# A change to a kernel

A Trainium2 kernel in raw Bass. Each change is traced through the code before it is run; then its result is given, and at the end why.

## The inputs

From the reference program:

~~~python
D_MODEL = 1024
BATCH = 1
SEQ = 512
DEPTH = 2
RET_HEADS = 4
RET_QK_DIM = D_MODEL // RET_HEADS
RET_V_DIM = 2 * RET_QK_DIM
RET_QK_W = RET_HEADS * RET_QK_DIM
RET_V_W = RET_HEADS * RET_V_DIM
RET_CHUNK = 128
ROPE_BASE = 10000.0
SB_HEADS = 16
SB_DIM = 64
SB_W = SB_HEADS * SB_DIM
SB_BLOCK = 128
D_FF = 4 * D_MODEL
N_MOD = 6
EPS = 1e-6
GN_EPS = 1e-5
IN_SPLITS = (RET_QK_W, RET_QK_W, RET_V_W, RET_V_W, SB_W, SB_W, SB_W, D_MODEL, D_MODEL)
IN_W = sum(IN_SPLITS)
kernel_name = "hybrid_retention_stickbreaking_gated_block"
_drawn_inputs = setup_inputs
def setup_inputs(seed: int = 0) -> dict:
    key = jax.random.key(seed)
    ks = jax.random.split(key, 16)
    f32 = jnp.float32
    def w(k, shape, fan_in):
        return jax.random.normal(k, shape, f32) * (fan_in ** -0.5)
    def gain(k, shape):
        return 1.0 + 0.02 * jax.random.normal(k, shape, f32)
    return {
        "x": jax.random.normal(ks[0], (BATCH, SEQ, D_MODEL), f32),
        "c": jax.random.normal(ks[1], (BATCH, D_MODEL), f32),
        "norm_mix_g": gain(ks[2], (DEPTH, D_MODEL)),
        "w_in": w(ks[3], (DEPTH, D_MODEL, IN_W), D_MODEL),
        "w_ret_out": w(ks[4], (DEPTH, RET_V_W, D_MODEL), RET_V_W),
        "w_sb_out": w(ks[5], (DEPTH, SB_W, D_MODEL), SB_W),
        "w_mix_out": w(ks[6], (DEPTH, D_MODEL, D_MODEL), D_MODEL),
        "norm_mlp_g": gain(ks[7], (DEPTH, D_MODEL)),
        "w_up": w(ks[8], (DEPTH, D_MODEL, D_FF), D_MODEL),
        "w_down": w(ks[9], (DEPTH, D_FF, D_MODEL), D_FF),
        "w_ada": w(ks[10], (DEPTH, D_MODEL, N_MOD * D_MODEL), D_MODEL),
        "b_ada": 0.02 * jax.random.normal(ks[11], (DEPTH, N_MOD * D_MODEL), f32),
        "final_g": gain(ks[12], (D_MODEL,)),
    }
def setup_inputs(seed=0):
    import zlib
    import numpy as np
    out = dict(_drawn_inputs(seed))
    spreads = {}
    factors = {'norm_mix_g': 3.283, 'norm_mlp_g': 2.876, 'final_g': 2.878}
    for name, (base, spread) in spreads.items():
        noise = np.random.default_rng([zlib.crc32(name.encode()), seed]).standard_normal(out[name].shape)
        drawn = base * np.exp(spread * noise) if base else spread * noise
        out[name] = __import__('jax').numpy.asarray(drawn.astype(out[name].dtype))
    for name, factor in factors.items():
        out[name] = (out[name] * factor).astype(out[name].dtype)
    return out
~~~

## The kernel

This version passes the check below. Parts that the changes do not touch are left out, as marked.

~~~python
import math
from contextlib import ExitStack
import numpy as np
import concourse.bass as bass
from concourse import mybir
P = 128
D = 1024
SEQ = 512
DEPTH = 2
KT = D // P
TB = SEQ // P
UNIT = 256
IN_W = 11264
RET_HEADS, RET_QK, RET_V = 4, 256, 512
SB_HEADS, SB_DIM = 16, 64
# ... lines 16 to 52 left out
HALF = SEQ // 2
HALVES = (slice(0, HALF), slice(HALF, SEQ))
# ... lines 55 to 64 left out
PAIRS = KT // 2
T1, T2, T3, T4 = range(4)
# ... lines 67 to 71 left out
    layer, at = divmod(2 * pair + unit, LAYER_UNITS)
# ... lines 73 to 82 left out
        self.eng, self.sem, self.base, self.count = eng, sem, 0, 0
# ... lines 84 to 91 left out
def hybrid_trunk(nc, x, c, norm_mix_g, w_in, w_ret_out, w_sb_out, w_mix_out, norm_mlp_g,
# ... lines 93 to 98 left out
    with ctx:
        def sb(name, shape, dt=f32):
            return ctx.enter_context(nc.sbuf_tensor(name, shape, dt))
        def sem(name):
            return ctx.enter_context(nc.semaphore(name))
# ... lines 104 to 107 left out
        y_hi = sb("y_hi", [P, KT, SEQ], f32r)
        y_lo = sb("y_lo", [P, KT, SEQ], f32r)
        first_y = nc.alloc_sbuf_tensor_at("first_y", [P, 2, KT, SEQ], f32, offset=y_base)
        ya_base = nc.sbuf_base
        ya = sb("ya", [P, KT, SEQ])
# ... lines 113 to 126 left out
        t_hi = nc.alloc_sbuf_tensor_at("t_hi", [P, 4, PAIRS, HALF], f32r, offset=slab_base)
        t_lo = nc.alloc_sbuf_tensor_at("t_lo", [P, 4, PAIRS, HALF], f32r, offset=work_base + 4 * 2048)
        wx_hi = nc.alloc_sbuf_tensor_at("wx_hi", [P, 2, 3, PAIRS, P], f32r, offset=work_base + 4 * 6144)
        wx_lo = nc.alloc_sbuf_tensor_at("wx_lo", [P, 2, 3, PAIRS, P], f32r, offset=ya_base)
# ... lines 131 to 133 left out
        before = sb("before", [P, P + 1])
# ... lines 135 to 162 left out
        x_tok = ya[:, :, :].rearrange("p a b -> p (a b)").rearrange("p (t d) -> p t d", t=TB)
        qk = part(0, 4, SEQ)
        qk_hi = y_hi[:, 4:8, :]
        v_lo = y_lo[:, 4:8, :]
        g_ret = part(4096, TB, SEQ)
        p_ret = part(P_AT, CAUSAL)
        p_hi = y_hi[:, 4:8, :].rearrange("p a b -> p (a b)")[:, 0:CAUSAL]
# ... lines 170 to 178 left out
        ada_rows = sb("ada_rows", [P, UNIT])
        v_next, v_sb = (part(at, TB, UNIT) for at in (0, 5120))
        terms = part(6144, 2, CAUSAL)
        causal_t, carry_t = slab[:, 0:CAUSAL], slab[:, CAUSAL:2 * CAUSAL]
        logits = slab[:, 2 * CAUSAL:4 * CAUSAL].rearrange("p (a n) -> p a n", a=2)
        gate_t = part(8704, SEQ)
        sg = part(0, KT, SEQ)
        merged_t = part(4096, 2, SEQ)
        relu_t = part(0, 2, SEQ)
        u_t = part(1024, 2, SEQ)
# ... lines 189 to 196 stand in the diff
        proj = ctx.enter_context(nc.psum_tensor("proj", [P, 2, SEQ], f32))
        att = ctx.enter_context(nc.psum_tensor("att", [P, 6, SEQ], f32))
        att_flat = att[:, :, :].rearrange("p b n -> p (b n)")
        at_layer = (part(6144, 2, SEQ), part(7168, SEQ))
        at_mlp = (part(0, 2, SEQ), part(1024, SEQ))
# ... lines 202 to 211 stand in the diff
            return att[:, 2 + g % 2, 0:HALF]
        def tail_late(j):
            return att[:, TAIL_BANKS[j], 0:HALF]
        def turned_out(t, half):
            return att[:, (2, 0)[t - 1] + half, :] if t in (1, 2) else proj[:, half, :]
        def final_ms(t):
# ... lines 218 to 224 left out
        def v_of(t):
            return att[:, 4 + t, :] if t < 2 else proj[:, t - 2, :]
# ... lines 227 to 266 left out
            sem("gate_used"), sem("merged_sum"), sem("merged_half"), sem("merged_ready"))
        u_ready, u_half, u_split = sem("u_ready"), sem("u_half"), sem("u_split")
        y_turned, y_stored, y_stored_dve = (
            sem("y_turned"), sem("y_stored"), sem("y_stored_dve"))
        dve_own, act_own = sem("dve_own"), sem("act_own")
        h_summed, t_made, t_half, t_ready = sem("h_summed"), sem("t_made"), sem("t_half"), sem("t_ready")
# ... lines 273 to 280 stand in the diff
        win_v, wret_v, wsb_v, wmix_v, wup_v, wdown_v, wada_v = map(
            tiles, (w_in, w_ret_out, w_sb_out, w_mix_out, w_up, w_down, w_ada))
        block = ctx.enter_context(nc.Block())
        @block.sync
        def _(sp):
            bias_rows = b_ada.rearrange("l (n p) -> (l n) p", p=P)
# ... lines 287 to 349 left out
        @block.gpsimd
        def _(pool):
# ... lines 352 to 369 left out
            pool.memset(ya[:, :, :], 0.0).then_inc(ya_cleared, 1)
            counted = 0
            def seven_low(layer, unit):
# ... lines 373 to 375 left out
                for k in range(0, KT, 2):
                    ins = pool.tensor_tensor(w_lo[:, 2 * s, k:k + 2, :], w_raw[:, s, k:k + 2, 0:P],
                                             w_hi[:, 2 * s, k:k + 2, :], ALU.subtract)
                ins.then_inc(seven_lo, 1)
                pool.wait_ge(seven_hi, 5 * q + 2)
                for k in range(0, KT, 4):
                    ins = pool.tensor_tensor(w_lo[:, 2 * s + 1, k:k + 4:2, :], sums_31[:, 0, k // 2:k // 2 + 2, :],
                                             w_hi[:, 2 * s + 1, k:k + 4:2, :], ALU.subtract)
                ins.then_inc(seven_lo, 1)
                pool.wait_ge(seven_hi, 5 * q + 3)
                for i in range(0, PAIRS, 2):
                    ins = pool.tensor_tensor(wx_lo[:, s, 0, i:i + 2, :], sums_31[:, 1, i:i + 2, :],
                                             wx_hi[:, s, 0, i:i + 2, :], ALU.subtract)
                ins.then_inc(seven_lo, 1)
                pool.wait_ge(seven_hi, 5 * q + 5)
                for k in range(1, KT, 4):
                    ins = pool.tensor_tensor(w_lo[:, 2 * s + 1, k:k + 3:2, :], w_raw[:, s, k:k + 3:2, P:2 * P],
                                             w_hi[:, 2 * s + 1, k:k + 3:2, :], ALU.subtract)
                ins.then_inc(lo_ready, 4)
            for layer in range(DEPTH):
                for unit, j, ks in low_order(layer):
# ... lines 397 to 403 left out
                    for k in range(ks.start, ks.stop, 2):
                        ins = pool.tensor_tensor(w_lo[:, slot, k:k + 2, :], w_raw[:, s, k:k + 2, P * j:P * (j + 1)],
                                                 w_hi[:, slot, k:k + 2, :], ALU.subtract)
                    ins.then_inc(lo_ready, (ks.stop - ks.start) // KH)
        @block.scalar
        def _(act):
# ... lines 410 to 424 left out
            for k in range(KT):
                if k % 2:
                    act.wait_ge(x_turned, k + 1)
                    act.activation(x_T[:, k, :], att[:, k % 6, :], ACT.Copy).then_inc(x_ready, 1)
# ... lines 429 to 432 left out
            def split_weights(pair, unit, j, part_of=None):
# ... lines 434 to 437 left out
                ins = act.activation(w_hi[:, 2 * s + j, ks, :], w_raw[:, s, ks, P * j:P * (j + 1)], ACT.Copy)
                if part_of != 0:
                    ins.then_inc(hi_ready, 2)
            def split_half(pair, unit, j, kh):
# ... lines 442 to 444 left out
                act.activation(w_hi[:, 2 * s + j, ks, :], w_raw[:, s, ks, P * j:P * (j + 1)],
                               ACT.Copy).then_inc(hi_ready, 1)
            def seven_split(pair, unit, which):
# ... lines 448 to 450 left out
                if which == 0:
                    act.wait_ge(raw_in[s], 16 * (pair + unit // 2 + 1))
                    ins = act.activation(w_hi[:, slot, :, :], w_raw[:, s, :, 0:P], ACT.Copy)
                elif which == 1:
                    act.wait_ge(sums_made, 3 * q + 1)
                    ins = act.activation(w_hi[:, slot + 1, 0:KT:2, :], sums_31[:, 0, :, :], ACT.Copy)
                elif which == 2:
# ... lines 458 to 464 stand in the diff
            def products(pair, unit, j):
                act.wait_ge(proj_done, 2 * plain(pair, unit) + j + 1)
            def added(pair, unit, half):
                act.wait_ge(bank_free[half], plain(pair, unit) + 2)
            def root(n, t):
                rstd = rstd_of(t)
                act.wait_ge(ms_done, 2 * n + t + 1)
                own.link(act.activation(rstd, rstd, ACT.Ln, bias=eps_c[:, :]))
                act.activation(rstd, rstd, ACT.Exp, scale=-0.5).then_inc(rstd_ready, 1)
            def copy_rows(i):
                act.wait_ge(rows_done, i + 1)
                cols = P * FIRST_PIECES[i][2]
                act.activation(row_sum[:, i % 2, 0:cols], att[:, 4 + i % 2, 0:cols], ACT.Copy).then_inc(rows_copied, 1)
            def final_root(t):
                act.wait_ge(ms_done, 4 * DEPTH + t + 1)
                own.link(act.activation(final_ms(t), final_ms(t), ACT.Ln, bias=eps_c[:, :]))
                act.activation(ret_rstd[:, 2 * t:2 * t + 2].rearrange("p (a b) -> p a b", b=1), final_ms(t),
                               ACT.Exp, scale=-0.5).then_inc(rstd_ready, 1)
                act.wait_ge(rstd_ready, 4 * DEPTH + t + 1)
            def store_second(t, turned):
                act.wait_ge(y_turned, turned)
                act.activation(x_tok[:, t, SEQ:2 * SEQ], turned_out(t, 1), ACT.Copy,
                               scale=final_rstd(t)).then_inc(y_stored, 1)
# ... lines 488 to 500 left out
            def first_root():
                act.wait_ge(ms_done, 2)
                own.link(act.activation(att[:, 0, :], att[:, 0, :], ACT.Ln, bias=eps_c[:, :]))
                act.activation(att[:, 0, :], att[:, 0, :], ACT.Exp, scale=-0.5).then_inc(rstd_ready, 2)
            def first_high(k):
# ... lines 506 to 510 left out
                else:
                    act.activation(h_hi[:, k, :], x_rooted[:, k - 4, :], ACT.Identity,
                                   bias=n_shift[:, k:k + 1], scale=n_scale[:, k:k + 1]).then_inc(h_half, 2)
# ... lines 514 to 560 left out
            def copy_ada(layer, i, batch):
                act.wait_ge(ada_added, 6 * layer + 3 * i + batch + 1)
                act.activation(ada_rows[:, :], att[:, ADA_BANK, 0:UNIT], ACT.Copy).then_inc(ada_copied, 1)
# ... lines 564 to 567 left out
            for layer in range(DEPTH):
# ... lines 569 to 588 left out
                for i in range(RET_LOOPS):
                    pair = first + RET_PAIRS * i
                    for j in range(2):
# ... lines 592 to 608 left out
                        for n in range(2):
                            act.wait_ge(qk_rotated, 2 * head + n + 1)
                            act.activation(qk_hi[:, 2 * n:2 * n + 2, :], qk[:, 2 * n:2 * n + 2, :],
                                           ACT.Copy).then_inc(qk_half, 1)
# ... lines 613 to 618 left out
                        for t in (2, 3, 0, 1):
                            act.activation(v_hi[:, t, :], v_of(t), ACT.Copy).then_inc(v_half, 1)
                        for half in range(2):
                            split_weights(pair, u + 5, half)
                        for n, j in enumerate((0, 1, 3, 2)):
                            act.wait_ge(probs_made, 4 * head + n + 1)
                            act.activation(p_hi[:, OFF[j]:OFF[j] + WID[j]], p_ret[:, OFF[j]:OFF[j] + WID[j]],
                                           ACT.Copy).then_inc(probs_half, 1)
                        for n in range(4):
                            if n == 2:
                                act.preload_act_table_set(EXP_LN)
                                act.wait_ge(moments_ready, head + 1)
                                own.link(act.activation(ret_rstd[:, :], moments[:, :, 1], ACT.Ln, bias=gn_eps_c[:, :],
                                                        scale=1.0 / RET_V))
                                act.activation(ret_rstd[:, :], ret_rstd[:, :], ACT.Exp,
                                               scale=-0.5).then_inc(ret_rstd_ready, 1)
                            unit, half = u + 4 + n // 2, n % 2
                            products(pair, unit, half)
                            act.activation(g_ret[:, n, :], proj[:, half, :], ACT.Sigmoid).then_inc(sig_ready, 1)
# ... lines 638 to 645 left out
                def store_k(pair, unit, half):
                    products(pair, unit, half)
                    act.activation(k_hi[:, half, :], proj[:, half, :], ACT.Copy).then_inc(k_half, 1)
                def store_q(pair, unit, half):
                    products(pair, unit, half)
                    act.activation(q_hi[:, half, :], proj[:, half, :], ACT.Copy,
                                   scale=SB_DIM ** -0.5).then_inc(q_half, 1)
                    split_weights(pair, unit + 2, half)
                def store_v(pair, unit, half, to=v_next):
                    products(pair, unit, half)
                    act.activation(to[:, 2 * half:2 * half + 2, :],
                                   proj[:, half, :].rearrange("p (a n) -> p a n", a=2),
                                   ACT.Copy).then_inc(bank_free[half], 1)
                def gate(pair, unit, half, dst, done):
                    products(pair, unit, half)
                    sigmoid(dst, proj[:, half, :]).then_inc(done, 1)
                    split_weights(pair, unit + 2, half)
                def logs(n):
                    for a in range(2):
                        act.wait_ge(z_done, 2 * n + a + 1)
                        own.link(act.activation(terms[:, a, :], scores_of(a), ACT.Abs))
                        own.link(act.activation(terms[:, a, :], terms[:, a, :], ACT.Exp, scale=-1.0))
# ... lines 668 to 671 left out
                def head_pair_out(n, tile):
                    act.wait_ge(sb_done, n + 1)
                    act.activation(y_hi[:, tile, :], att[:, SB_OUT_BANK:SB_OUT_BANK + 1, :], ACT.Copy).then_inc(sb_half, 1)
# ... lines 675 to 686 left out
                def group(pair, g, at, last):
                    n = 8 * layer + 2 * g
                    logs(n)
                    for half in range(2):
                        act.wait_ge(gate_used, 8 * layer + 2 * g + half + 1)
                        products(pair, at, half)
                        act.activation(gate_t, proj[:, half, :], ACT.Sigmoid).then_inc(bank_free[half], 1)
# ... lines 694 to 712 left out
                    if last:
                        products(pair, at + 2, 0)
                        act.activation(sg[:, 2, :], proj[:, 0, :], ACT.Sigmoid).then_inc(bank_free[0], 1)
                        split_weights(pair, at + 4, 0)
                        products(pair, at + 2, 1)
                        act.activation(sg[:, 3, :], proj[:, 1, :], ACT.Sigmoid).then_inc(bank_free[1], 1)
# ... lines 719 to 739 left out
                for m in range(4):
                    for half in range(2):
                        act.wait_ge(merged_sum, KT * layer + 2 * m + half + 1)
                        act.activation(h_hi[:, 2 * m + half, :], merged_t[:, half, :], ACT.Copy).then_inc(merged_half, 1)
# ... lines 744 to 747 left out
                        split_weights(first, MIX + m + 2, half)
                        added(first, MIX + m, half)
                        square(2 * layer + 1, 2 * m + half, at_mlp)
                norm_tail(2 * layer + 1, first, MIX + 2, at_mlp)
                def split_t(which):
                    act.wait_ge(t_made, 4 * layer + which + 1)
                    act.activation(t_hi[:, which, :, :], t_sum[:, which, :, :], ACT.Copy).then_inc(t_half, 1)
# ... lines 755 to 764 stand in the diff
                        if m < 3:
                            seven_split(pair, at + 1, which)
                        elif which in (0, 4):
                            split_weights(pair, at + 1, which // 4)
                    if m == 0:
                        products(pair - 4, MLP + 7, 1)
# ... lines 771 to 797 stand in the diff
                    for m in range(4):
                        if f >= FIRST_SEVEN:
                            up_seven(pair, f, m)
                            continue
                        for half in range(2):
                            k = 2 * m + half
                            products(pair, MLP + m, half)
                            act.activation(relu_t[:, half, :], proj[:, half, :], ACT.Relu).then_inc(bank_free[half], 1)
                            act.wait_ge(u_ready, KT * (4 * layer + f) + k + 1)
                            act.activation(y_hi[:, k, :], u_t[:, half, :], ACT.Copy).then_inc(u_half, 1)
                            split_weights(pair, MLP + m + 2, half)
                def down(pair, f, last):
                    for m in range(4 if not last else 2 if layer < DEPTH - 1 else 3):
                        for half in range(2):
# ... lines 812 to 816 left out
                            elif not last:
                                for which in ((0,), (1, 2, 3, 4))[half]:
                                    seven_split(pair + 4, MLP, which)
                                if f == FIRST_SEVEN - 1:
                                    for which in ((T1, T2), (T3, T4))[half]:
# ... lines 822 to 840 left out
        @block.tensor
        def _(pe):
# ... lines 843 to 882 left out
            def first_products(ks, js=(0, 1)):
                for j in js:
# ... lines 885 to 887 left out
                    for k in ks:
                        if j == js[0]:
                            pe.wait_ge(h_ready, 2 * (k + 1))
                        for m, (w, a) in enumerate(((w_hi, h_hi), (w_hi, h_lo), (w_lo, h_hi))):
                            last = pe.matmul(proj[:, j, :], w[:, j, k, :], a[:, k, :],
# ... lines 893 to 929 left out
            def turn_ada(layer, i, batch):
                pe.wait_ge(ada_copied, 6 * layer + 3 * i + batch + 1)
                for j in range(2):
                    last = pe.transpose(att[:, ADA_BANK, UNIT + P * j:UNIT + P * (j + 1)],
                                        ada_rows[:, P * j:P * (j + 1)], ident[:, :])
# ... lines 935 to 940 left out
            def half_unit(pair, unit, j, hi, lo, tile_ready=None, between=None, between_at=KT // 2):
# ... lines 942 to 945 left out
                for k in range(KT):
# ... lines 947 to 950 left out
                    for n, (w, a) in enumerate(((w_hi, hi), (w_hi, lo), (w_lo, hi))):
                        last = pe.matmul(proj[:, j, :], w[:, slot, k, :], a[:, k, :],
# ... lines 953 to 1076 left out
            def normed_unit(n, pair, unit, buffers):
                for t in range(2):
                    k0 = 0
                    for step in (1, 1, 1, 1, 1, 1, 1, 1) if t == 0 else (1, 1, 1, 1, 4):
                        for j in range(2):
# ... lines 1082 to 1085 left out
                            for k in range(k0, k0 + step):
                                if j == 0:
                                    pe.wait_ge(h_ready, NORM_STEPS * n + KT * t + k + 1)
                                for m, (w, a) in enumerate(((w_hi, h_hi), (w_hi, h_lo), (w_lo, h_hi))):
                                    last = pe.matmul(proj[:, j, HALVES[t]], w[:, slot, k, :], a[:, k, HALVES[t]],
# ... lines 1091 to 1096 left out
            for layer in range(DEPTH):
                first = layer * LAYER_PAIRS
                for i in range(RET_LOOPS):
# ... lines 1100 to 1151 left out
                    first_unit(pair, 12, y_hi, y_lo, gated_ready, (4, 4))
                    for m in range(1, 4):
                        whole_unit(pair, 12 + m, y_hi, y_lo)
# ... lines 1155 to 1215 left out
                for m in range(6):
                    hi, lo, unit = (y_hi, y_lo, SB_OUT + m) if m < 4 else (h_hi, h_lo, SB_OUT + m)
# ... lines 1218 to 1222 left out
                def half_product(n, w, at, rows, bank, begins, ends):
                    for i in range(PAIRS):
                        for j, (b, a) in enumerate(((0, 0), (0, 1), (1, 0))):
                            last = pe.matmul(bank, w[b][at(i)], rows[a](i), start=begins and i == j == 0,
                                             stop=ends and i == PAIRS - 1 and j == 2, skip_group_check=True)
                    last.then_inc(made[n], 1)
                wx, wide, t = (wx_hi, wx_lo), (w_hi, w_lo), (t_hi, t_lo)
                def h_block(odd, tokens):
                    return [lambda i, h=h: h[:, 2 * i + odd, HALVES[tokens]] for h in (h_hi, h_lo)]
                def t_block(which):
                    return [lambda i, x=x: x[:, which, i, :] for x in t]
                def in_slot(slot, odd):
                    return lambda i: (slice(None), slot, 2 * i + odd, slice(None))
                def in_extra(s, n):
                    return lambda i: (slice(None), s, n, i, slice(None))
                def fourth(pair, f, m):
                    q, s = seven(layer, f, m), m % 2
                    pe.wait_ge(lo_ready, 8 * pair + 4 * (MLP + m) + 4 + LO_CREDIT)
                    pe.wait_ge(joined_22, q + 1)
                    half_product(4, wide, in_slot(2 * s + 1, 1), t_block(T4), chain_bank(q), False, True)
# ... lines 1243 to 1267 stand in the diff
                    for m in range(4):
                        if m == f == 0:
                            normed_unit(2 * layer + 1, pair, MLP, at_mlp)
                        elif f < FIRST_SEVEN:
                            whole_unit(pair, MLP + m, h_hi, h_lo)
                        else:
                            up_seven(pair, f, m)
                    for m in range(4 if f < QUARTERS - 1 else 2 if layer < DEPTH - 1 else 3):
                        for half in range(2):
                            begins = m == half == 0
                            half_unit(pair, MLP + 4 + m, half, y_hi, y_lo,
                                      (lambda k: pe.wait_ge(u_split, KT * (4 * layer + f) + k + 1)) if begins else None,
# ... lines 1280 to 1283 left out
                if layer < DEPTH - 1:
                    tail_units(2 * layer + 2, first + 4 * (QUARTERS - 1), MLP + 6, y_hi, y_lo, at_layer)
                else:
                    final_unit(first + 4 * (QUARTERS - 1), MLP + 7, y_hi, y_lo, at_layer)
# ... lines 1288 to 1299 left out
        @block.vector
        def _(dve):
# ... lines 1302 to 1316 left out
            dve.tensor_tensor(c_act[:, :], c_act[:, :], vecs[:, 0, :], ALU.mult).then_inc(c_ready, 1)
            def add_square(n, k, buffers):
                if 1 <= k <= KT - 2:
# ... lines 1320 to 1323 left out
                    dve.tensor_tensor(sq_sum, sq[:, 0, :] if k == 1 else sq_sum, sq[:, k % 2, :],
                                      ALU.add).then_inc(sq_used, 2 if k in (1, 6) else 1)
            def add_last_square(n, t, buffers):
# ... lines 1327 to 1329 left out
                dve.tensor_tensor(sq_sum, sq_sum, buffers[0][:, 0, HALVES[t]], ALU.add).then_inc(sq_used, 1)
# ... lines 1331 to 1333 left out
            def weigh_rows(acc, raw, done):
                own.link(dve.tensor_scalar(acc, raw[:, 0, :], c_act[:, 0:1], None, ALU.mult))
                for k in range(1, KT):
                    ins = dve.scalar_tensor_tensor(acc, raw[:, k, :], c_act[:, k:k + 1], acc, ALU.mult, ALU.add)
# ... lines 1338 to 1348 left out
            def take_first(i):
# ... lines 1350 to 1352 left out
                if which == 0:
                    ins = dve.tensor_tensor(n_shift[:, cols], att[:, 1, cols], mod[:, cols], ALU.add)
                else:
                    scale = slice(KT + tile, KT + tile + n)
                    own.link(dve.scalar_tensor_tensor(mod[:, scale], att[:, 1, scale], 1.0, mod[:, scale], ALU.add, ALU.add))
                    ins = dve.tensor_tensor(n_scale[:, cols], mod[:, scale], vecs[:, 1, cols], ALU.mult)
                ins.then_inc(first_taken, 1)
                dve.wait_ge(first_taken, i + 1)
            def first_scale(k):
# ... lines 1362 to 1365 left out
                dve.scalar_tensor_tensor(att[:, 2 + k % 2, :], x_T[:, k, :], n_scale[:, k:k + 1], att[:, 0, :],
                                         ALU.mult, ALU.mult).then_inc(x_normed, 2)
            def first_low(k):
                dve.wait_ge(h_half, 2 * (k + 1))
                dve.scalar_tensor_tensor(h_lo[:, k, :], att[:, 2 + k % 2, :], n_shift[:, k:k + 1], h_hi[:, k, :],
                                         ALU.add, ALU.subtract).then_inc(h_ready, 2)
            def first_rooted(k):
                dve.tensor_tensor(x_rooted[:, k - 4, :], x_T[:, k, :], att[:, 0, :], ALU.mult).then_inc(x_normed, 2)
            def first_whole(k):
                if k >= 6:
                    dve.wait_ge(h_ready, 2 * (k - 1))
                own.mark(dve.tensor_scalar(att[:, 2 + k % 2, :], x_rooted[:, k - 4, :], n_scale[:, k:k + 1],
                                           n_shift[:, k:k + 1], ALU.mult, ALU.add))
            def first_rest(k):
                own.settle()
                dve.wait_ge(h_half, 2 * (k + 1))
                dve.tensor_tensor(h_lo[:, k, :], att[:, 2 + k % 2, :], h_hi[:, k, :], ALU.subtract).then_inc(h_ready, 2)
# ... lines 1383 to 1401 left out
            def scale_and_shift(layer, which):
# ... lines 1403 to 1405 left out
                own.mark(dve.scalar_tensor_tensor(n_scale[:, ds(KT * n, KT)], mod[:, ds(shift + KT, KT)], 1.0,
                                                  gain[:, ds(layer * KT, KT)], ALU.add, ALU.mult))
# ... lines 1408 to 1411 left out
            def take_ada(layer, i, batch):
# ... lines 1413 to 1417 left out
                ins = dve.tensor_tensor(cols, cols, turned, ALU.add)
# ... lines 1419 to 1430 left out
            def add_tail(n, j, t, pair, unit, gate_col):
# ... lines 1432 to 1435 left out
                else:
                    products(pair, unit, j)
                    dve.scalar_tensor_tensor(x, tail_late(j), gate, x, ALU.mult, ALU.add).then_inc(tail_added, 1)
            def scale_step(n, g):
# ... lines 1440 to 1444 left out
                dve.scalar_tensor_tensor(scaled(g), x_T[:, k, HALVES[t]], n_scale[:, ds(KT * n + k, 1)],
                                         rstd_of(t), ALU.mult, ALU.mult).then_inc(x_normed, 1)
            def low_step(n, g):
                k, t = g % KT, g // KT
                dve.wait_ge(h_half, NORM_STEPS * n + g + 1)
                dve.scalar_tensor_tensor(h_lo[:, k, HALVES[t]], scaled(g), n_shift[:, ds(KT * n + k, 1)],
                                         h_hi[:, k, HALVES[t]], ALU.add, ALU.subtract).then_inc(h_ready, 1)
            def add_part_square(n, k, t, buffers):
# ... lines 1453 to 1455 left out
                dve.tensor_tensor(sq_sum, sq_sum, buffers[0][:, k % 2, HALVES[t]], ALU.add).then_inc(sq_used, 1)
# ... lines 1457 to 1501 left out
            def apply_gain(k, cols):
                dve.tensor_scalar(y_T[:, k, cols], x_T[:, k, cols], vecs[:, 5, k:k + 1], None,
                                  ALU.mult).then_inc(x_normed, 1)
            def store_first(t, turned):
                dve.wait_ge(y_turned, turned)
                dve.tensor_scalar(x_tok[:, t, 0:SEQ], turned_out(t, 0), final_rstd(t), None,
                                  ALU.mult).then_inc(y_stored_dve, 1)
# ... lines 1509 to 1530 left out
            for layer in range(DEPTH):
                first = layer * LAYER_PAIRS
                dve.sem_inc(ada_summed, ADA_CREDIT)
                for i in range(RET_LOOPS):
                    pair = first + RET_PAIRS * i
                    for h in range(2):
# ... lines 1537 to 1543 left out
                        for n in range(2):
# ... lines 1545 to 1555 left out
                            dve.tensor_tensor(b, b, rot_too, ALU.add).then_inc(qk_rotated, 1)
# ... lines 1557 to 1559 left out
                        for n in range(2):
                            dve.wait_ge(qk_half, 2 * head + n + 1)
                            dve.tensor_tensor(qk_lo[:, 2 * n:2 * n + 2, :], qk[:, 2 * n:2 * n + 2, :],
                                              qk_hi[:, 2 * n:2 * n + 2, :], ALU.subtract).then_inc(qk_ready, 1)
# ... lines 1564 to 1570 left out
                        for j in (0, 1, 3, 2):
                            dve.tensor_tensor(p_ret[:, OFF[j]:OFF[j] + WID[j]], att_flat[:, OFF[j]:OFF[j] + WID[j]],
                                              decay_t[:, 0:WID[j]], ALU.mult).then_inc(probs_made, 1)
# ... lines 1574 to 1594 left out
                        own.mark(dve.tensor_tensor(mean_diff[:, :], stats[:, :, 1], stats[:, :, 4], ALU.subtract))
                        own.mark(dve.tensor_tensor(moments[:, :, 0], stats[:, :, 1], stats[:, :, 4], ALU.add))
                        own.link(dve.tensor_tensor(moments[:, :, 1], stats[:, :, 2], stats[:, :, 5], ALU.add))
                        own.link(dve.scalar_tensor_tensor(mean_diff[:, :], mean_diff[:, :], RET_V / 4.0,
                                                          mean_diff[:, :], ALU.mult, ALU.mult))
                        own.link(dve.tensor_scalar(moments[:, :, 0], moments[:, :, 0], 0.5, None, ALU.mult))
                        dve.tensor_tensor(moments[:, :, 1], moments[:, :, 1], mean_diff[:, :],
                                          ALU.add).then_inc(moments_ready, 1)
                        dve.wait_ge(ret_rstd_ready, head + 1)
                        for t in range(TB):
                            dve.tensor_scalar(qk[:, t, :], att[:, RET_BANKS[t], :], moments[:, t, 0:1],
                                              ret_rstd[:, t:t + 1], ALU.subtract, ALU.mult).then_inc(ret_normed, 1)
# ... lines 1607 to 1610 left out
                        for e in range(4):
# ... lines 1612 to 1615 left out
                            own.link(dve.tensor_tensor(gated_t, g_ret[:, e, :], att[:, TURNED_BANKS[e], :], ALU.mult))
                            own.link(dve.tensor_copy(y_hi[:, 4 * h + e, :], gated_t))
                            dve.tensor_tensor(y_lo[:, 4 * h + e, :], gated_t, y_hi[:, 4 * h + e, :],
                                              ALU.subtract).then_inc(ret_gated, 1)
                            dve.wait_ge(ret_gated, 4 * head + e + 1)
                    for m in range(4):
                        for half in range(2):
                            products(pair, 12 + m, half)
                            k = 2 * m + half
                            free(dve.tensor_tensor(ya[:, k, :], ya[:, k, :], proj[:, half, :], ALU.add), half)
# ... lines 1626 to 1636 left out
                def log_weights(n, a):
                    dve.wait_ge(log_ready, 2 * n + a + 1)
                    own.link(dve.scalar_tensor_tensor(terms[:, a, :], scores_of(a), 0.0, terms[:, a, :],
                                                      ALU.max, ALU.add))
                    own.link(dve.tensor_tensor_scan(logits[:, a, ::-1], carry_t[:, ::-1], terms[:, a, ::-1],
                                                    0.0, ALU.mult, ALU.add))
                    dve.tensor_tensor(logits[:, a, :], scores_of(a), logits[:, a, :],
                                      ALU.subtract).then_inc(logits_ready, 1)
# ... lines 1645 to 1647 left out
                def low_output(n, tile):
                    dve.wait_ge(sb_half, n + 1)
                    dve.tensor_tensor(y_lo[:, tile, :], att[:, SB_OUT_BANK:SB_OUT_BANK + 1, :], y_hi[:, tile, :],
                                      ALU.subtract).then_inc(sb_ready, 1)
                def low_k(n):
                    dve.wait_ge(k_half, n + 1)
                    free(dve.tensor_tensor(k_lo[:, n % 2, :], proj[:, n % 2, :], k_hi[:, n % 2, :],
                                           ALU.subtract), n % 2)
                def low_q(n):
                    dve.wait_ge(q_half, n + 1)
                    free(dve.scalar_tensor_tensor(q_lo[:, n % 2, :], proj[:, n % 2, :], SB_DIM ** -0.5,
                                                  q_hi[:, n % 2, :], ALU.mult, ALU.subtract), n % 2)
# ... lines 1660 to 1672 left out
                def group(pair, g, at, last):
                    n = 8 * layer + 2 * g
                    for half in range(2):
                        log_weights(n, half)
                        taken(pair, at, half)
                        dve.tensor_tensor(ya[:, ds(2 * g + half, 1), :], ya[:, ds(2 * g + half, 1), :],
                                          gate_t.rearrange("p (a n) -> p a n", a=1), ALU.mult).then_inc(gate_used, 1)
# ... lines 1680 to 1701 left out
                for m in range(6):
                    for half in range(2):
                        k = 2 * (m % 4) + half
                        if m < 4:
                            products(first, SB_OUT + m, half)
                            free(dve.tensor_tensor(merged_t[:, half, :], proj[:, half, :], sg[:, k, :], ALU.mult), half)
                            taken(first, SB_OUT + m, half)
                            dve.tensor_tensor(merged_t[:, half, :], merged_t[:, half, :], ya[:, k, :],
                                              ALU.add).then_inc(merged_sum, 1)
                            dve.wait_ge(merged_half, KT * layer + k + 1)
                            dve.tensor_tensor(h_lo[:, k, :], merged_t[:, half, :], h_hi[:, k, :],
                                              ALU.subtract).then_inc(merged_ready, 1)
# ... lines 1714 to 1717 left out
                def sum_h(i):
                    dve.tensor_tensor(ya[:, 2 * i:2 * i + 2, :], h_hi[:, 2 * i:2 * i + 2, :], h_lo[:, 2 * i:2 * i + 2, :],
                                      ALU.add).then_inc(h_summed, 1)
                def sum_t(which):
                    b11, b12, b21, b22 = (ya[:, odd:KT:2, HALVES[tokens]] for odd in range(2) for tokens in range(2))
                    t = [t_sum[:, n, :, :] for n in range(4)]
                    if which == T1:
                        dve.wait_ge(h_summed, PAIRS * (layer + 1))
                        ins = dve.tensor_tensor(t[T1], b11, b12, ALU.subtract)
                    elif which == T2:
                        dve.wait_ge(t_made, 4 * layer + 1)
                        ins = dve.tensor_tensor(t[T2], b22, t[T1], ALU.add)
                    elif which == T3:
                        ins = dve.tensor_tensor(t[T3], b22, b12, ALU.subtract)
                    else:
                        dve.wait_ge(t_made, 4 * layer + 2)
                        ins = dve.tensor_tensor(t[T4], t[T2], b21, ALU.subtract)
                    ins.then_inc(t_made, 1)
                def low_t(which):
                    dve.wait_ge(t_half, 4 * layer + which + 1)
                    dve.tensor_tensor(t_lo[:, which, :, :], t_sum[:, which, :, :], t_hi[:, which, :, :],
                                      ALU.subtract).then_inc(t_ready, 1)
                def sum_weights(pair, f, m):
                    q, s, block = seven(layer, f, m), m % 2, raw_block(m % 2)
                    dve.wait_ge(raw_in[s], 16 * (pair + (MLP + m) // 2 + 1))
                    if q > 0:
                        dve.wait_ge(seven_lo, 3 * q)
# ... lines 1745 to 1798 stand in the diff
                        low_u(f, 2 * m + 1)
                def quarter(pair, f, last):
                    for m in range(4):
                        if f >= FIRST_SEVEN:
                            up_seven(pair, f, m)
                            continue
                        for half in range(2):
# ... lines 1806 to 1808 left out
                            dve.tensor_tensor(u_t[:, half, :], relu_t[:, half, :], relu_t[:, half, :],
                                              ALU.mult).then_inc(u_ready, 1)
                            dve.wait_ge(u_half, n + 1)
                            dve.tensor_tensor(y_lo[:, k, :], u_t[:, half, :], y_hi[:, k, :],
                                              ALU.subtract).then_inc(u_split, 1)
                    for m in range(4 if not last else 2 if layer < DEPTH - 1 else 3):
                        for half in range(2):
# ... lines 1816 to 1819 left out
                            if f == FIRST_SEVEN - 1:
                                for i in ((0, 1), (2, 3))[half] if m == 0 else ():
                                    sum_h(i)
                                for which in ((T1, T2), (T3, T4))[half] if m == 1 else ():
# ... lines 1824 to 1828 left out
                            if f == FIRST_SEVEN - 1 and k in (5, 6):
                                for which in ((T1, T2), (T3, T4))[k - 5]:
                                    low_t(which)
                            if last and layer < DEPTH - 1:
                                dve.memset(ya[:, 2 * k, :], 0.0)
                                dve.memset(ya[:, 2 * k + 1, :], 0.0)
# ... lines 1835 to 1869 left out
~~~

## The check

Each version is built for the chip and then run in the instruction-level simulator with its race detector on. The run must end, and the outputs must be finite and agree with the reference within bounds. A version can fail by a data race, a semaphore race, a deadlock, NaN or inf, wrong values, a read of memory that it has not written, or a refusal by the build. The simulator fills memory that was never written with NaN and refuses most reads of bytes that still belong to an earlier tile.

## Change 1, to the kernel above

~~~diff
--- before.py
+++ after.py
@@ -189,8 +189,7 @@
         y_T = part(2048, KT, SEQ)
         t_sum = part(2048, 4, PAIRS, HALF)
         sums_31 = slab[:, 4 * PAIRS * HALF:4 * PAIRS * HALF + 2 * PAIRS * P].rearrange("p (a i n) -> p a i n", a=2, i=PAIRS)
-        sums_24 = ya[:, 6:8, :].rearrange("p a n -> p (a n)").rearrange("p (a i n) -> p a i n", a=2, i=PAIRS)
-        fifth = ada_rows
+        fifth = relu_t[:, 1, 0:HALF]
         def raw_block(s):
             return w_raw[:, s, :, :].rearrange("p k n -> p (k n)").rearrange("p (i q n) -> p q i n", i=PAIRS, q=4)
         A11, A21, A12, A22 = range(4)
@@ -202,10 +201,11 @@
         TAIL_BANKS = (4, 5)
         def chain_bank(q):
             return att[:, q % 2, 0:HALF]
-        def second_bank(q):
-            return att[:, 2 + q % 2, 0:HALF]
-        def fifth_bank(q):
-            return att[:, 4 + q % 2, 0:HALF]
+        FIRST_TILE, FIFTH = att[:, 2, :], att[:, 3, 0:HALF]
+        def u_bank(k):
+            return att[:, 4 + k % 2, :]
+        def sums_24(m):
+            return (att[:, 4:6, :] if m == 0 else proj[:, :, :]).rearrange("p a (i n) -> p a i n", i=PAIRS)
         def rstd_of(t):
             return att[:, t, 0:HALF]
         def scaled(g):
@@ -273,8 +273,8 @@
         sums_made, seven_hi, seven_lo, sums_lo = (
             sem("sums_made"), sem("seven_hi"), sem("seven_lo"), sem("sums_lo"))
         made = [None] + [sem(f"made{n}") for n in range(1, 8)]
-        first_copied, sixth_copied, fifth_copied, chain_copied = (
-            sem("first_copied"), sem("sixth_copied"), sem("fifth_copied"), sem("chain_copied"))
+        first_copied, sixth_copied, fifth_copied = sem("first_copied"), sem("sixth_copied"), sem("fifth_copied")
+        u_relued = sem("u_relued")
         joined_11, joined_12, joined_22 = sem("joined_11"), sem("joined_12"), sem("joined_22")
         def tiles(w):
             return w.rearrange("l (k p) n -> p l k n", p=P)
@@ -458,7 +458,7 @@
                     ins = act.activation(wx_hi[:, s, 0, :, :], sums_31[:, 1, :, :], ACT.Copy)
                 elif which == 3:
                     act.wait_ge(sums_made, 3 * q + 3)
-                    ins = act.activation(wx_hi[:, s, 1:3, :, :], sums_24, ACT.Copy)
+                    ins = act.activation(wx_hi[:, s, 1:3, :, :], sums_24(m), ACT.Copy)
                 else:
                     ins = act.activation(w_hi[:, slot + 1, 1:KT:2, :], w_raw[:, s, 1:KT:2, P:2 * P], ACT.Copy)
                 ins.then_inc(seven_hi, 1)
@@ -755,10 +755,11 @@
                 def high_u(f, k):
                     n = KT * (4 * layer + f) + k
                     act.wait_ge(u_ready, n + 1)
-                    act.activation(y_hi[:, k, :], u_t[:, k % 2, :], ACT.Copy).then_inc(u_half, 1)
-                def take_chain(q):
+                    act.activation(y_hi[:, k, :], u_bank(k), ACT.Copy).then_inc(u_half, 1)
+                def relu_second(q):
                     act.wait_ge(made[4], q + 1)
-                    act.activation(relu_t[:, 1, 0:HALF], chain_bank(q), ACT.Copy).then_inc(chain_copied, 1)
+                    act.wait_ge(joined_22, q + 1)
+                    act.activation(u_t[:, 1, :], att[:, q % 2, :], ACT.Relu, scale=-1.0).then_inc(u_relued, 1)
                 def up_seven(pair, f, m):
                     q, at = seven(layer, f, m), MLP + m
                     def ahead(which):
@@ -771,27 +772,36 @@
                     else:
                         act.wait_ge(made[7], q)
                     ahead(0)
+                    if m > 0:
+                        high_u(f, 2 * m - 2)
                     act.wait_ge(made[1], q + 1)
+                    if m > 0:
+                        act.wait_ge(joined_11, q)
                     act.activation(relu_t[:, 0, 0:HALF], chain_bank(q), ACT.Copy).then_inc(first_copied, 1)
                     ahead(1)
                     act.wait_ge(made[5], q + 1)
                     if m > 0:
                         act.wait_ge(joined_22, q)
-                    act.activation(fifth[:, :], fifth_bank(q), ACT.Copy).then_inc(fifth_copied, 1)
+                    act.activation(fifth, FIFTH, ACT.Copy).then_inc(fifth_copied, 1)
                     ahead(2)
+                    if m > 0:
+                        relu_second(q - 1)
                     ahead(3)
-                    if m > 0:
-                        take_chain(q - 1)
                     ahead(4)
                     act.wait_ge(made[6], q + 1)
+                    if m > 0:
+                        act.wait_ge(joined_12, q)
                     act.activation(relu_t[:, 0, HALF:SEQ], chain_bank(q), ACT.Copy).then_inc(sixth_copied, 1)
                     if m > 0:
                         high_u(f, 2 * m - 1)
-                    high_u(f, 2 * m)
+                    act.wait_ge(joined_12, q + 1)
+                    act.wait_ge(joined_11, q + 1)
+                    act.activation(u_t[:, 0, :], FIRST_TILE, ACT.Relu).then_inc(u_relued, 1)
                     if m == 3:
+                        high_u(f, 2 * m)
                         act.wait_ge(made[7], q + 1)
                         split_weights(pair, at + 2, 0)
-                        take_chain(q)
+                        relu_second(q)
                         high_u(f, 2 * m + 1)
                         split_weights(pair, at + 2, 1)
                 def up(pair, f):
@@ -1243,25 +1253,25 @@
                 def up_seven(pair, f, m):
                     q, s = seven(layer, f, m), m % 2
                     pe.wait_ge(seven_lo, 3 * q + 1)
-                    if q >= 2:
-                        pe.wait_ge(chain_copied, q - 1)
+                    if m >= 2:
+                        pe.wait_ge(u_ready, KT * (4 * layer + f) + 2 * m - 2)
                     half_product(1, wide, in_slot(2 * s, 0), h_block(0, 0), chain_bank(q), True, False)
                     if f == FIRST_SEVEN and m == 0:
                         pe.wait_ge(t_ready, 4 * layer + 4)
                     pe.wait_ge(seven_lo, 3 * q + 3)
-                    if q >= 2:
-                        pe.wait_ge(joined_12, q - 1)
-                    half_product(5, wx, in_extra(s, 0), t_block(T1), fifth_bank(q), True, False)
+                    if q > 0:
+                        pe.wait_ge(joined_12, q)
+                    half_product(5, wx, in_extra(s, 0), t_block(T1), FIFTH, True, False)
                     if m > 0:
                         fourth(pair, f, m - 1)
                     pe.wait_ge(sums_lo, q + 1)
                     pe.wait_ge(first_copied, q + 1)
                     half_product(6, wx, in_extra(s, 1), t_block(T2), chain_bank(q), False, False)
                     pe.wait_ge(fifth_copied, q + 1)
-                    half_product(3, wx, in_extra(s, 2), h_block(1, 1), fifth_bank(q), False, True)
-                    if q >= 2:
-                        pe.wait_ge(joined_11, q - 1)
-                    half_product(2, wide, in_slot(2 * s, 1), h_block(1, 0), second_bank(q), True, True)
+                    half_product(3, wx, in_extra(s, 2), h_block(1, 1), FIFTH, False, True)
+                    if m > 0:
+                        pe.wait_ge(u_ready, KT * (4 * layer + f) + 2 * m - 1)
+                    half_product(2, wide, in_slot(2 * s, 1), h_block(1, 0), FIRST_TILE[:, 0:HALF], True, True)
                     pe.wait_ge(sixth_copied, q + 1)
                     half_product(7, wide, in_slot(2 * s + 1, 0), t_block(T3), chain_bank(q), False, False)
                 def quarter(pair, f):
@@ -1745,54 +1755,54 @@
                     dve.tensor_tensor(sums_31, block[:, A21:A21 + 1, :, :].to_broadcast([P, 2, PAIRS, P]),
                                       block[:, A11:A22 + 1:3, :, :], ALU.add).then_inc(sums_made, 1)
                     dve.wait_ge(sums_made, 3 * q + 1)
-                    dve.scalar_tensor_tensor(sums_24[:, 0, :, :], block[:, A11, :, :], -1.0, sums_31[:, 1, :, :],
+                    dve.scalar_tensor_tensor(sums_24(m)[:, 0, :, :], block[:, A11, :, :], -1.0, sums_31[:, 1, :, :],
                                              ALU.mult, ALU.subtract).then_inc(sums_made, 1)
                     dve.wait_ge(sums_made, 3 * q + 2)
-                    dve.tensor_tensor(sums_24[:, 1, :, :], block[:, A12, :, :], sums_24[:, 0, :, :],
+                    dve.tensor_tensor(sums_24(m)[:, 1, :, :], block[:, A12, :, :], sums_24(m)[:, 0, :, :],
                                       ALU.subtract).then_inc(sums_made, 1)
                 def low_sums(f, m):
                     q, s = seven(layer, f, m), m % 2
                     dve.wait_ge(seven_hi, 5 * q + 4)
-                    dve.tensor_tensor(wx_lo[:, s, 1:3, :, :], sums_24, wx_hi[:, s, 1:3, :, :],
+                    dve.tensor_tensor(wx_lo[:, s, 1:3, :, :], sums_24(m), wx_hi[:, s, 1:3, :, :],
                                       ALU.subtract).then_inc(sums_lo, 1)
                 def low_u(f, k):
                     dve.wait_ge(u_half, KT * (4 * layer + f) + k + 1)
-                    dve.tensor_tensor(y_lo[:, k, :], u_t[:, k % 2, :], y_hi[:, k, :], ALU.subtract).then_inc(u_split, 1)
-                def square_u(j, bound):
-                    dve.scalar_tensor_tensor(u_t[:, j, :], relu_t[:, j, :], 0.0, relu_t[:, j, :], bound,
+                    dve.tensor_tensor(y_lo[:, k, :], u_bank(k), y_hi[:, k, :], ALU.subtract).then_inc(u_split, 1)
+                def square_first(q):
+                    dve.wait_ge(u_relued, 2 * q + 1)
+                    dve.tensor_tensor(u_bank(0), u_t[:, 0, :], FIRST_TILE, ALU.mult).then_inc(u_ready, 1)
+                def square_second(q):
+                    dve.wait_ge(u_relued, 2 * q + 2)
+                    dve.scalar_tensor_tensor(u_bank(1), u_t[:, 1, :], -1.0, att[:, q % 2, :], ALU.mult,
                                              ALU.mult).then_inc(u_ready, 1)
                 def join_22(q):
                     dve.wait_ge(made[7], q + 1)
                     dve.wait_ge(fifth_copied, q + 1)
-                    dve.tensor_tensor(relu_t[:, 1, HALF:SEQ], fifth[:, :], chain_bank(q), ALU.add).then_inc(joined_22, 1)
-                def square_second(q):
-                    dve.wait_ge(chain_copied, q + 1)
-                    dve.wait_ge(joined_22, q + 1)
-                    square_u(1, ALU.min)
+                    dve.tensor_tensor(att[:, q % 2, HALF:SEQ], fifth, chain_bank(q), ALU.add).then_inc(joined_22, 1)
                 def up_seven(pair, f, m):
                     q = seven(layer, f, m)
                     if m > 0:
+                        square_first(q - 1)
                         join_22(q - 1)
-                        low_u(f, 2 * m - 2)
                     if m < 3:
                         sum_weights(pair, f, m + 1)
+                    if m > 0:
+                        low_u(f, 2 * m - 2)
+                        square_second(q - 1)
+                    if m < 3:
                         low_sums(f, m + 1)
-                    if m > 0:
-                        square_second(q - 1)
-                    dve.wait_ge(made[3], q + 1)
-                    dve.wait_ge(sixth_copied, q + 1)
-                    dve.tensor_tensor(relu_t[:, 0, HALF:SEQ], relu_t[:, 0, HALF:SEQ], fifth_bank(q),
-                                      ALU.add).then_inc(joined_12, 1)
                     if m > 0:
                         low_u(f, 2 * m - 1)
                     dve.wait_ge(made[2], q + 1)
                     dve.wait_ge(first_copied, q + 1)
-                    dve.tensor_tensor(relu_t[:, 0, 0:HALF], relu_t[:, 0, 0:HALF], second_bank(q),
+                    dve.tensor_tensor(FIRST_TILE[:, 0:HALF], relu_t[:, 0, 0:HALF], FIRST_TILE[:, 0:HALF],
                                       ALU.add).then_inc(joined_11, 1)
-                    dve.wait_ge(joined_12, q + 1)
-                    dve.wait_ge(joined_11, q + 1)
-                    square_u(0, ALU.max)
+                    dve.wait_ge(made[3], q + 1)
+                    dve.wait_ge(sixth_copied, q + 1)
+                    dve.tensor_tensor(FIRST_TILE[:, HALF:SEQ], relu_t[:, 0, HALF:SEQ], FIFTH,
+                                      ALU.add).then_inc(joined_12, 1)
                     if m == 3:
+                        square_first(q)
                         join_22(q)
                         low_u(f, 2 * m)
                         square_second(q)
~~~

### Trace

1. Hunks in order.
 - `fifth` moves from `ada_rows` to `relu_t[:, 1, 0:HALF]`. `sums_24` leaves `ya[:, 6:8, :]`.
 - Banks: `FIRST_TILE` is att bank 2, `FIFTH` is bank 3 columns 0:256, `u_bank(k)` is bank 4 or 5, and `sums_24(m)` is banks 4 and 5 for m = 0, otherwise both proj banks.
 - `chain_copied` goes and `u_relued` comes.
 - Scalar: `seven_split` reads `sums_24(m)`, `high_u` reads `u_bank`, `relu_second` replaces `take_chain`, and waits on `joined_11/12/22` are added.
 - Tensor: the waits before products 1, 5 and 2 change.
 - Vector: sums go to PSUM, squares go to `u_bank`, joins go into banks 2 and q%2, and `up_seven` is reordered.

2. Operand legality. The Trainium skill's PSUM page allows a VectorE instruction one PSUM tensor input and 4-byte writes.
 - The second sum reads `block` and `sums_31`, both SBUF. The third reads `block` and `sums_24(m)[:, 0]`, one PSUM input.
 - `square_first` reads `u_t` and `FIRST_TILE`. `square_second` reads `u_t` and att.
 - `join_22` reads `fifth` (SBUF) and the chain. The `joined_11` and `joined_12` adds each pair `relu_t` with one PSUM operand. `low_u` and `low_sums` have one each.
 - In the weight splits GpSimd still reads only `sums_31`, `w_raw`, `w_hi` and `wx_hi`. All are legal.
 - Shape: [P, 2, 512] becomes [P, 2, 4, 128], equal to `wx_hi[:, s, 1:3]`.

3. Arithmetic. First tile: relu(x)·x = relu(x)². Second tile: `scale=-1.0` gives r = relu(-y), then (r·-1)·y = relu(-y)². The old code squared min(y, 0), the same value. Bank q%2 holds the finished chain in 0:256 and `fifth` plus the chain at product 7 in 256:512, the same values that `relu_t[:, 1, :]` held before.

4. Does product 1 of a later trip hit bank q%2 while it is still read? For m = 2 the wait is `u_ready` at base+2, which follows `square_second` of m = 0. That square waited for `relu_second`. For m = 3 it is base+4, covering m = 1. For m = 0 and 1 the previous quarter's `down` waited for every `u_split`, hence every square. Product 1's `start=True` clears bits over the bank, but the DVE-written upper half is already consumed by then. Closed.

5. Chain bank within a trip: product 1, Scalar copy, product 6 behind `first_copied`, Scalar copy, product 7 behind `sixth_copied`, then `join_22` behind `made[7]`. `fourth` waits `joined_22`, and `relu_second` waits `made[4]` and `joined_22`. `square_second` waits `u_relued` at 2q+2. No two engines share the bank at once.

6. Bank 2: product 2 at m = 1 waits base+1, the square of the first tile of m = 0, which follows the Scalar Relu. `joined_11` waits `made[2]`. `joined_12` follows it on Vector and also waits `made[3]`. Relu waits for both, so no Scalar read overlaps a Vector write. Bank 3: product 5 waits `joined_12` at q, the last reader, and product 3 waits `fifth_copied`. The single fifth bank is therefore safe.

7. Vector read-after-write on its own results. `square_first` reads what the joins wrote; `u_relued` was raised after Scalar waited on both joins. `square_second` reads `join_22`'s half, ordered through the `joined_22` wait in `relu_second`. `low_u` reads `u_bank` through `u_half`. The third sum waits `sums_made`. Each has a semaphore chain.

8. SBUF reuse.
 - `relu_t[:, 0, 0:HALF]` is rewritten after `joined_11` at q, its upper half after `joined_12` at q, and `fifth` after `joined_22` at q.
 - `u_t[:, 0]` is rewritten after `high_u(2m-2)`, or after `high_u(2m-1)` which waits a later `u_ready`. `u_t[:, 1]` of trip q-1 follows the previous trip's `high_u(2m-3)`.
 - At m = 0 the earlier quarter's last `relu_second` and `high_u` supply the same order where that quarter is a seven-product one; after the plain quarter Scalar's `u_ready` and `products` waits do. `part(0..2047)` does not meet `t_sum` or `t_lo` at 2048.

9. Does proj collide when it holds sums? `up_seven` at m = 0 writes sums for m = 1 after Vector's own reads of the previous `down`, behind its wait on `sums_made` at 3q+1. PE's `up_seven` never writes proj. The next PE writer is `down`, behind product 6 of m = 3, which waited `sums_lo` at q+1. That increment follows `seven_hi` 5q+4, so both Scalar's and Vector's reads of the last sums are finished. Closed.

10. Banks 4 and 5: the m = 0 sums are read by Scalar, then by `low_sums`, before the trip m = 1 writes `u_bank(0)`. At the next quarter, `low_u` of tile 7 has waited `u_half` before new sums come. Tail units reach these banks after the last `u_split` waits. The exact lines placing m = 0's sums in `down` are left out.

11. Deadlock, middle trip m = 1 (q). Scalar: `high_u(0)` needs `square_first(q-1)`, which needs the Relu ending trip 0. It copies product 1, then `ahead(1)` needs Vector's sums, which come after `join_22(q-1)` on `made[7]` of trip 0. `fourth(q-1)` needs that join only, then `relu_second(q-1)` runs. Vector: `low_u(0)` and `square_second(q-1)` are then satisfied, `ahead(3)` feeds `low_sums`, and `high_u(1)` feeds `low_u(1)`. PE: products 6, 3 and 2 need `fifth_copied` and base+1, all earlier. Then `joined_11`, `joined_12`, Relu. No cycle.

12. Last trip m = 3: Relu, `square_first`, `high_u(6)`, `join_22` on `made[7]`, `low_u(6)`. `relu_second` needs the fourth product of m = 3, whose call lies in left-out lines. The old `take_chain(q)` needed the same `made[4]`. The new `joined_22` wait before it is met by `join_22`, which depends on nothing later from Scalar. A call inside `down`'s first half, before tile 6 or 7, has what it needs: `relu_second` waits on it, and behind that `square_second`, tile 7 and `split_weights(pair, at + 2, 1)`.

13. Names: `sums_24(m)` in Scalar's `seven_split` relies on an `m` from the left-out lines that also form `q`. The printed lines neither show it nor contradict it. The new functions are called after att and proj exist. `u_relued` increments come only from Scalar, in order 2q+1, 2q+2, so no wait is met by a foreign increment.

14. Forecast: no fault emerges on the printed lines. The riskiest access is proj holding weight sums between two `down` phases, closed by `pe.wait_ge(sums_lo, q + 1)` at the last trip. The remaining doubt is the unseen `m` and the unseen call of `fourth`.

Verdict before the run: it passes the check (chance of passing: 82 in 100).

### Result

The version passed the check. It also gave the right result on a Trainium2 chip.

## Why change 1 passed

A near version failed with a data race:

~~~text
PsumBankConflict: PSUM bank conflict (core 0): DVE READ(att) and the earlier PE WRITE(att) both use PSUM bank 4, partitions 0-31, and nothing orders them: the earlier instruction is PE instruction #4499 and engine DVE is only synchronized with PE instructions through #4487.
Prior Instruction I-10209 :  PE Matmult out=[dt.float32@att_set+1024:[[3072, 128], [1, 256]]] in=[dt.float32r@h_hi_set+3584:[[4096, 128], [1, 256]], dt.float32r@w_lo_set+896:[[4096, 128], [1, 128]]] start_tensor_calc=False stop_tensor_calc=True tile_size=(128, 128) tile_position=(0, 0)  update:S[made2]++1
[cut]
~~~

From that version to this one (the hunks that bear on the fault; 4 others are left out):

~~~diff
--- before.py
+++ after.py
@@ -202,8 +202,5 @@
         def chain_bank(q):
             return att[:, q % 2, 0:HALF]
-        def second_bank(q):
-            return att[:, 2 + q % 2, 0:HALF]
-        def fifth_bank(q):
-            return att[:, 2 + q % 2, HALF:SEQ]
+        FIRST_TILE, FIFTH = att[:, 2, :], att[:, 3, 0:HALF]
         def u_bank(k):
             return att[:, 4 + k % 2, :]
@@ -1270,6 +1269,8 @@
                     half_product(6, wx, in_extra(s, 1), t_block(T2), chain_bank(q), False, False)
                     pe.wait_ge(fifth_copied, q + 1)
-                    half_product(3, wx, in_extra(s, 2), h_block(1, 1), fifth_bank(q), False, True)
-                    half_product(2, wide, in_slot(2 * s, 1), h_block(1, 0), second_bank(q), True, True)
+                    half_product(3, wx, in_extra(s, 2), h_block(1, 1), FIFTH, False, True)
+                    if m > 0:
+                        pe.wait_ge(u_ready, KT * (4 * layer + f) + 2 * m - 1)
+                    half_product(2, wide, in_slot(2 * s, 1), h_block(1, 0), FIRST_TILE[:, 0:HALF], True, True)
                     pe.wait_ge(sixth_copied, q + 1)
                     half_product(7, wide, in_slot(2 * s + 1, 0), t_block(T3), chain_bank(q), False, False)
@@ -1791,14 +1792,14 @@
                     if m < 3:
                         low_sums(f, m + 1)
-                    dve.wait_ge(made[3], q + 1)
-                    dve.wait_ge(sixth_copied, q + 1)
-                    dve.tensor_tensor(fifth_bank(q), relu_t[:, 0, HALF:SEQ], fifth_bank(q),
-                                      ALU.add).then_inc(joined_12, 1)
                     if m > 0:
                         low_u(f, 2 * m - 1)
                     dve.wait_ge(made[2], q + 1)
                     dve.wait_ge(first_copied, q + 1)
-                    dve.tensor_tensor(second_bank(q), relu_t[:, 0, 0:HALF], second_bank(q),
+                    dve.tensor_tensor(FIRST_TILE[:, 0:HALF], relu_t[:, 0, 0:HALF], FIRST_TILE[:, 0:HALF],
                                       ALU.add).then_inc(joined_11, 1)
+                    dve.wait_ge(made[3], q + 1)
+                    dve.wait_ge(sixth_copied, q + 1)
+                    dve.tensor_tensor(FIRST_TILE[:, HALF:SEQ], relu_t[:, 0, HALF:SEQ], FIFTH,
+                                      ALU.add).then_inc(joined_12, 1)
                     if m == 3:
                         square_first(q)
~~~

The easiest place to break is att bank 2, where product 2 writes `FIRST_TILE[:, 0:HALF]` while Vector has work on the join of the other half. The deciding rule, in the message and in the Trainium skill's page on PSUM, is that two engines must be ordered per bank and quadrant, even at disjoint columns.

The near version kept product 5 and 3 in `fifth_bank(q)`, the upper half of the bank whose lower half was `second_bank(q)`. Its `joined_12` add read that half after `made[3]` and `sixth_copied` only, while PE went straight on to product 2. The message fits: the PE write is at att+1024, att's bank 2, with update `made2`. It ends at #4499, and Vector was synchronized through #4487. The gap of 12 is one `half_product`, 4 by 3 matmuls. The Vector instruction is not printed; that add is the likely one.

Here `FIFTH` sits in att bank 3, and `dve.wait_ge(made[2], q + 1)` now stands before both joins, so Vector touches bank 2 only after product 2. Going the other way, `pe.wait_ge(u_ready, KT * (4 * layer + f) + 2 * m - 1)` keeps the next product 2 behind `square_first`. The one fifth bank is protected by `pe.wait_ge(joined_12, q)`. This version passed in the simulator and on the chip; no chip run of the near version is shown.

The trace in hindsight. The forecast was right. Step 6 decided it: it put both joins behind `made[2]`, the next product 2 behind base+1, and product 5 behind `joined_12` at q. The printed lines that separate this version from the failing one include the first two; whether the wait before product 5 also differs is not shown.

Step 11 is false where it says "`fourth(q-1)` needs that join only": `fourth` also runs `pe.wait_ge(lo_ready, 8 * pair + 4 * (MLP + m) + 4 + LO_CREDIT)`. No cycle follows from it, since Pool's increment waits `seven_hi` at 5q+5, raised by Scalar's earlier high part.

Steps 10, 12 and 13 rested on left-out lines: the place of the m = 0 sums, the last call of `fourth`, and the `m` inside `seven_split`. The passing run settles those doubts for this build.

To carry over. When a change regroups PSUM tiles so that two products share one bank, check that each Vector or Scalar access to either half is ordered against every matmul into the whole bank, by its own wait or by a wait on the tensor engine, not only against the product whose columns it reads.
